# A change to a kernel

A Trainium2 kernel in Tile for eight cores. Each change is traced through the code before it is run; then its result is given, and at the end why.

## The reference

~~~python
import jax, jax.numpy as jnp
from jax import lax
import numpy as np
D_MODEL = 1024
BATCH = 1
SEQ = 1024
DEPTH = 1
D_MIX = D_MODEL
D_A = D_MIX // 2
D_B = D_MIX - D_A
HEADS_A = 4
HEAD_DIM_A = D_A // HEADS_A
HEADS_B = 8
CHUNK = 128
CONV_B_WIDTH = 31
D_FF = 2816
CONV_F_WIDTH = 3
D_IN = 2 * D_A + 2 * D_B
LN_EPS = 1e-5
DEEPNORM_ALPHA = (2.0 * DEPTH) ** 0.25
DEEPNORM_BETA = (8.0 * DEPTH) ** -0.25
kernel_name = "hybrid_sgu_conformer_convffn_deepnorm"
def _layernorm(x, g, b):
    xf = x.astype(jnp.float32)
    mu = jnp.mean(xf, axis=-1, keepdims=True)
    var = jnp.mean(jnp.square(xf - mu), axis=-1, keepdims=True)
    y = (xf - mu) * lax.rsqrt(var + LN_EPS)
    return (y * g.astype(jnp.float32) + b.astype(jnp.float32)).astype(x.dtype)
def _causal_depthwise_conv(x, w, b):
    k = w.shape[0]
    y = lax.conv_general_dilated(
        x, w[:, None, :].astype(x.dtype), window_strides=(1,),
        padding=[(k - 1, 0)], dimension_numbers=("NWC", "WIO", "NWC"),
        feature_group_count=x.shape[-1])
    return y + b
def setup_float32(seed: int = 0) -> dict:
    key = jax.random.key(0)
    ks = jax.random.split(key, 24)
    f32 = jnp.float32
    nrm = lambda k, shape, s: jax.random.normal(k, shape, f32) * s
    gain = lambda k, shape: 1.0 + nrm(k, shape, 0.02)
    return {
        "x": jax.random.normal(ks[0], (BATCH, SEQ, D_MODEL), f32),
        "w_in": nrm(ks[1], (D_MODEL, D_IN), D_MODEL ** -0.5),
        "b_in": nrm(ks[2], (D_IN,), 0.02),
        "ln_a_g": gain(ks[3], (HEADS_A, HEAD_DIM_A)),
        "ln_a_b": nrm(ks[4], (HEADS_A, HEAD_DIM_A), 0.02),
        "w_spatial": nrm(ks[5], (HEADS_A, CHUNK, CHUNK), CHUNK ** -0.5),
        "b_spatial": gain(ks[6], (HEADS_A, CHUNK)),
        "conv_b_w": nrm(ks[7], (CONV_B_WIDTH, D_B), CONV_B_WIDTH ** -0.5),
        "conv_b_b": nrm(ks[8], (D_B,), 0.02),
        "ln_b_g": gain(ks[9], (D_B,)),
        "ln_b_b": nrm(ks[10], (D_B,), 0.02),
        "w_out": nrm(ks[11], (D_MIX, D_MODEL), D_MIX ** -0.5 * DEEPNORM_BETA),
        "b_out": nrm(ks[12], (D_MODEL,), 0.02),
        "ln1_g": gain(ks[13], (D_MODEL,)),
        "ln1_b": nrm(ks[14], (D_MODEL,), 0.02),
        "w_up": nrm(ks[15], (D_MODEL, 2 * D_FF), D_MODEL ** -0.5),
        "conv_f_w": nrm(ks[16], (CONV_F_WIDTH, 2 * D_FF), CONV_F_WIDTH ** -0.5),
        "conv_f_b": nrm(ks[17], (2 * D_FF,), 0.02),
        "w_down": nrm(ks[18], (D_FF, D_MODEL), D_FF ** -0.5 * DEEPNORM_BETA),
        "ln2_g": gain(ks[19], (D_MODEL,)),
        "ln2_b": nrm(ks[20], (D_MODEL,), 0.02),
    }
def _token_mixing(x, w_in, b_in, ln_a_g, ln_a_b, w_spatial, b_spatial,
                  conv_b_w, conv_b_b, ln_b_g, ln_b_b, w_out, b_out):
    bsz, seq, _ = x.shape
    n_chunks = seq // CHUNK
    h = x @ w_in + b_in
    za, zb = h[..., :2 * D_A], h[..., 2 * D_A:]
    za = jax.nn.gelu(za, approximate=False)
    u, v = za[..., :D_A], za[..., D_A:]
    v = _layernorm(v.reshape(bsz, seq, HEADS_A, HEAD_DIM_A), ln_a_g, ln_a_b)
    v = v.reshape(bsz, n_chunks, CHUNK, HEADS_A, HEAD_DIM_A)
    causal = jnp.tril(jnp.ones((CHUNK, CHUNK), dtype=w_spatial.dtype))
    ws = w_spatial * causal
    sv = jnp.einsum("hts,bcshd->bcthd", ws, v) + b_spatial.T[None, None, :, :, None]
    y_a = u * sv.reshape(bsz, seq, D_A)
    a_b, g_b = zb[..., :D_B], zb[..., D_B:]
    yb = a_b * jax.nn.sigmoid(g_b)
    yb = _causal_depthwise_conv(yb, conv_b_w, conv_b_b)
    y_b = jax.nn.silu(_layernorm(yb, ln_b_g, ln_b_b))
    y = jnp.concatenate([y_a, y_b], axis=-1)
    return y @ w_out + b_out
def _conv_ffn(x, w_up, conv_f_w, conv_f_b, w_down):
    h = _causal_depthwise_conv(x @ w_up, conv_f_w, conv_f_b)
    gate, val = h[..., :D_FF], h[..., D_FF:]
    return (jax.nn.silu(gate) * val) @ w_down
def reference_float32(x, w_in, b_in, ln_a_g, ln_a_b, w_spatial, b_spatial, conv_b_w, conv_b_b,
              ln_b_g, ln_b_b, w_out, b_out, ln1_g, ln1_b, w_up, conv_f_w, conv_f_b,
              w_down, ln2_g, ln2_b):
    for _ in range(DEPTH):
        mix = _token_mixing(x, w_in, b_in, ln_a_g, ln_a_b, w_spatial, b_spatial,
                            conv_b_w, conv_b_b, ln_b_g, ln_b_b, w_out, b_out)
        x = _layernorm(DEEPNORM_ALPHA * x + mix, ln1_g, ln1_b)
        ffn = _conv_ffn(x, w_up, conv_f_w, conv_f_b, w_down)
        x = _layernorm(DEEPNORM_ALPHA * x + ffn, ln2_g, ln2_b)
    return x
_first_inputs = setup_float32
def setup_float32(seed=0):
    import zlib
    import numpy as np
    out = dict(_first_inputs(seed))
    spreads = {}
    factors = {'b_in': 6.759,
     'ln_a_g': 8.0,
     'ln_a_b': 8.0,
     'b_spatial': 8.0,
     'conv_b_b': 7.041,
     'ln_b_g': 8.0,
     'ln_b_b': 8.0,
     'b_out': 3.441,
     'ln1_b': 2.753,
     'conv_f_b': 7.042,
     'ln2_g': 2.835,
     'ln2_b': 2.95}
    for name, (base, spread) in spreads.items():
        noise = np.random.default_rng([zlib.crc32(name.encode()), seed]).standard_normal(out[name].shape)
        drawn = base * np.exp(spread * noise) if base else spread * noise
        out[name] = __import__('jax').numpy.asarray(drawn.astype(out[name].dtype))
    for name, factor in factors.items():
        out[name] = (out[name] * factor).astype(out[name].dtype)
    return out
_narrow_inputs = setup_float32
def setup_float32(seed=0):
    out = dict(_narrow_inputs(seed))
    wider = {'ln_a_g': 8.09,
     'ln_a_b': 8.6,
     'b_spatial': 5.33,
     'ln_b_g': 4.86,
     'ln_b_b': 4.64,
     'b_out': 3.39,
     'ln2_g': 3.15,
     'ln2_b': 3.19}
    for name, times in wider.items():
        mean = out[name].mean()
        out[name] = (mean + times * (out[name] - mean)).astype(out[name].dtype)
    return out
_drawn_inputs = setup_float32
def setup_float32(seed=0):
    import zlib
    import numpy as np
    out = dict(_drawn_inputs(seed))
    spreads = {}
    factors = {}
    for name, (base, spread) in spreads.items():
        noise = np.random.default_rng([zlib.crc32(name.encode()), seed]).standard_normal(out[name].shape)
        drawn = base * np.exp(spread * noise) if base else spread * noise
        out[name] = __import__('jax').numpy.asarray(drawn.astype(out[name].dtype))
    for name, factor in factors.items():
        out[name] = (out[name] * factor).astype(out[name].dtype)
    return out
def setup_inputs():
    return {k: jnp.asarray(v).astype(jnp.bfloat16) for k, v in setup_float32(0).items()}
def reference(**inputs):
    out = reference_float32(**{k: v.astype(jnp.float32) for k, v in inputs.items()})
    return jax.tree.map(lambda v: v.astype(jnp.bfloat16), out)
~~~

## The kernel

This version passes the check below. Parts that the changes do not touch are left out, as marked.

~~~python
import numpy as np
import ml_dtypes
import concourse.bass as bass
import concourse.tile as tile
from contextlib import ExitStack
from concourse import mybir
from concourse.libnrt import PhysicalAddress, logical_to_physical_core_id
from concourse.kernels.custom_comms.operand import get_peer_info
BF = mybir.dt.bfloat16
F32 = mybir.dt.float32
ALU = mybir.AluOpType
ACTF = mybir.ActivationFunctionType
ALPHA = 2.0 ** 0.25
EPS = 1e-5
G8 = [list(range(8))]
DFF = 2816
FF = 352
FFB = [(0, 128), (128, 128), (256, 96)]
RT2 = 0.7071067811865476
SHARD8 = ("core_a", "core_b", "hbm")
def input_shard_spec():
    return {"w_down": (SHARD8, None), "x": (None, SHARD8, None)}
def _consts():
    bf = ml_dtypes.bfloat16
    eye = np.eye(128, dtype=np.float32)
    hi = np.float32(np.float32(ALPHA).astype(bf))
    lo = np.float32(np.float32(ALPHA - float(hi)).astype(bf))
    tri = np.triu(np.ones((128, 128), np.float32))
    sel = np.zeros((128, 2, 32), np.float32)
    comb = np.zeros((128, 128), np.float32)
    for p in range(128):
        for s in range(2):
            sel[p, s, 16 * s + p % 16] = 1.0
        comb[p, p % 32::32] = 0.25
    dm = np.tile(np.eye(32, dtype=np.float32), (4, 1))
    pm = np.zeros((128, 4, 36), np.float32)
    for i in range(4):
        for s in range(31):
            pm[s, i, 30 - s + i] = 1.0
    early = np.concatenate([eye, dm, pm.reshape(128, 144)], axis=1)
    rest = np.concatenate([hi * eye, lo * eye, tri, comb, sel.reshape(128, 64)], axis=1)
    return early.astype(bf), rest.astype(bf)
class _InOrder:
    def __init__(self, tc, eng):
        self._tc, self._eng = tc, eng
    def __getattr__(self, name):
        fn = getattr(self._eng, name)
        def call(*a, **k):
            ins = fn(*a, **k)
            self._tc.keep_in_program_order(ins)
            return ins
        return call
def kernel(tc, ins, outs):
    nc = tc.nc
    full = lambda h: h[tuple(slice(None) for _ in h.shape)]
    ins = {k: full(v) for k, v in ins.items()}
    outf = full(outs[0]).flatten_outer_dims()
    x = ins["x"].flatten_outer_dims()
    eye_c, rest_c = _consts()
    eye_d = nc.inline_tensor(eye_c, name="eyed")
    rest_d = nc.inline_tensor(rest_c, name="restd")
    T, V, A, G, S = (_InOrder(tc, e) for e in (nc.tensor, nc.vector, nc.scalar, nc.gpsimd, nc.sync))
    with ExitStack() as st:
        P = st.enter_context(tc.tile_pool(name="p", bufs=1))
        W2 = st.enter_context(tc.tile_pool(name="w2", bufs=3))
        PS = st.enter_context(tc.tile_pool(name="ps", bufs=8, space=bass.MemoryType.PSUM))
        def bank(dt=F32):
            return PS.tile([128, 512 if dt == F32 else 1024], dt, tag="b", name="bank")
        def sb(shape, dt=BF, name=None, tag=None):
            return P.tile(shape, dt, name=name, tag=tag or name)
# ... lines 71 to 78 stand in the diff
        S.dma_start(out=xs[:], in_=x[:, :])
        early = sb([128, 304], BF, "early")
        ident, dmask, perm = early[:, 0:128], early[:, 128:160], early[:31, 160:304]
        A.dma_start(out=early[:], in_=eye_d[:, :])
        pid = nc.partition_id()
        hv = pid % 2
# ... lines 85 to 91 stand in the diff
        def send(dst, src, sem, wait=None, **kw):
            inc = cc.remote_dma_broadcast_einops(dst, src, remote_sem=sems[sem], **kw)
            tc.keep_in_program_order(cc.last_trigger)
            cc.wait_inc(sems[sem], inc, acquire=[dst if wait is None else wait])
        w_in = ins["w_in"].rearrange("(k p) n -> p k n", p=128)
        wzb = sb([128, 8, 2, 64], BF, "wzb")
        for ag in (1, 0):
            S.dma_start(out=wzb[:, :, ag, :], in_=w_in[:, :, bass.ds(pid * 64 + 1024 + 512 * ag, 64)])
        wv = [sb([128, 4, 128], BF, f"wv{i}") for i in range(2)]
        load_wv = lambda i: S.dma_start(out=wv[i][:], in_=w_in[:, 4 * i:4 * i + 4, bass.ds(head * 128 + 512, 128)])
        load_wv(0)
        zz = sb([128, 512], BF, "zz")
        V.memset(zz[:], 0.0)
        ones = sb([1, 512], BF, "ones")
        V.memset(ones[:], 1.0)
        bi = ins["b_in"].rearrange("(q c) -> q c", c=512).rearrange("(o q) c -> o q c", o=1)
        bag = sb([1, 2, 64], BF, "bag")
        A.dma_start(out=bag[:], in_=bi[:, 2:4, bass.ds(pid * 64, 64)])
        tp = sb([31, 64], BF, "tp")
        G.dma_start(out=tp[:], in_=ins["conv_b_w"][:, bass.ds(pid * 64, 64)])
        buv = sb([1, 2, 128], BF, "buv")
        A.dma_start(out=buv[:], in_=bi[:, 0:2, bass.ds(head * 128, 128)])
        dsc = sb([1, 8], F32, "dsc")
        V.memset(dsc[:], 0.0)
        A.activation(dsc[:, 0:4], dsc[:, 4:8], ACTF.Sigmoid)
        mhalf = sb([128, 4], F32, "mhalf")
        V.memset(mhalf[:], -0.5)
        yb = sb([128, 2, 264], BF, "yb")
        V.memset(yb[:, :, 0:8], 0.0)
        def dummy(n):
            d = bank()
            for _ in range(n):
                T.matmul(d[:], zz[:, 0:128], zz[:], start=True, stop=True)
        PC = [(0, 2), (2, 2), (4, 2), (6, 2)]
        where = {k: (i, k - k0) for i, (k0, n) in enumerate(PC) for k in range(k0, k0 + n)}
        for i, (k0, n) in enumerate(PC):
            b = bank(BF)
            for q in range(n):
                T.transpose(b[:, q * 128:(q + 1) * 128], xs[:, (k0 + q) * 128:(k0 + q + 1) * 128], ident)
            xsT = sb([128, n * 128], BF, f"xsT{i}")
            V.tensor_copy(xsT[:], b[:, 0:n * 128])
            send(xin[i][:].rearrange("p (r f) -> p r f", r=8), xsT[:], S_X + i, wait=xin[i][:],
                 repeat="R p f -> S p R f")
        V.tensor_copy(wv[1][0:1, 0, 0:1], xsT[0:1, 0:1])
        load_wv(1)
        wu = sb([128, 8, 128], BF, "wu")
        S.dma_start(out=wu[:], in_=w_in[:, :, bass.ds(head * 128, 128)])
        wsn = sb([128, 128], BF, "wsn")
        S.dma_start(out=wsn[:], in_=ins["w_spatial"][bass.ds(head, 1), :, :].rearrange("o t s -> t (o s)"))
        rest = sb([128, 576], BF, "rest")
        ahi, alo, tri, comb = (rest[:, i * 128:(i + 1) * 128] for i in range(4))
        sel = rest[:, 512:576]
        S.dma_start(out=rest[:], in_=rest_d[:, :])
        wo = [sb([128, 4, 1024], BF, f"wo{i}") for i in range(2)]
        def load_wo(i, h):
            S.dma_start(out=wo[i][:, 2 * h:2 * h + 2, :], in_=w_out_v[:, 4 * i + 2 * h:4 * i + 2 * h + 2, :])
# ... lines 148 to 155 stand in the diff
        V.memset(one2[:], 1.0)
        pg, pa, pv, pu = bank(), bank(), bank(), bank()
        W = [sb([128, 36, 32], BF, f"W{g}") for g in range(2)]
        def bias_zb():
            for ag, ps in ((1, pg), (0, pa)):
                for grp in range(2):
                    for i in range(4):
                        T.matmul(ps[32 * i:32 * i + 32, grp * 256:(grp + 1) * 256], bag[:, ag, grp * 32:(grp + 1) * 32],
                                 ones[:, 0:256], start=False, stop=False, skip_group_check=True,
                                 tile_position=(0, 32 * i))
        def conv_taps():
            b = bank()
            for g in range(2):
                for i in range(4):
                    T.matmul(b[32 * i:32 * i + 32, g * 64:g * 64 + 36], tp[:, g * 32:(g + 1) * 32],
                             perm[:, i * 36:(i + 1) * 36], start=(g == 0), stop=True, skip_group_check=True,
                             tile_position=(0, 32 * i))
            Vt = sb([128, 2, 36], BF, "Vt")
            V.tensor_copy(Vt[:], b[:, 0:128].rearrange("p (g r) -> p g r", g=2)[:, :, 0:36])
            for g in range(2):
                V.tensor_tensor(W[g][:], Vt[:, g, :].unsqueeze(2).broadcast_to([128, 36, 32]),
                                dmask.unsqueeze(1).broadcast_to([128, 36, 32]), ALU.mult)
        dummy(6)
        def blk(k):
            i, q = where[k]
            return xin[i], q * 128, PC[i][1] * 128
        def mm_zb(k):
            t, o, w = blk(k)
            xt = t[:].rearrange("p (r f) -> p r f", r=8)
            for ag, ps in ((1, pg), (0, pa)):
                for grp in range(2):
                    for i in range(4):
                        T.matmul(ps[32 * i:32 * i + 32, grp * 256:(grp + 1) * 256],
                                 wzb[:, k, ag, grp * 32:(grp + 1) * 32], xt[:, :, o + i:o + 128:4],
                                 start=(k == 0 and grp == 0), stop=(k == 7), skip_group_check=True,
                                 tile_position=(0, 32 * i))
        def mm_v(k):
            t, o, w = blk(k)
            for c in range(4):
                T.matmul(pv[:, c * 128:(c + 1) * 128], t[:, bass.ds(hv * (4 * w) + (c * w + o), 128)],
                         wv[k // 4][:, k % 4, :], start=(k == 0 and c == 0), stop=(k == 7), skip_group_check=True)
        def mm_u(k):
            t, o, w = blk(k)
            xt = t[:].rearrange("p (r f) -> p r f", r=8)
            T.matmul(pu[:], wu[:, k, :], xt[:, bass.ds(hv * 4, 4), o:o + 128],
                     start=(k == 0), stop=False, skip_group_check=True)
        mm_zb(0)
        mm_zb(1)
        bias_zb()
        mm_v(0)
        mm_v(1)
        conv_taps()
        mm_zb(2)
        mm_zb(3)
        for c in range(4):
            T.matmul(pv[:, c * 128:(c + 1) * 128], ones[:, 0:128], buv[:, 1, :], start=False, stop=False,
                     skip_group_check=True)
        mm_v(2)
        mm_zb(4)
        mm_zb(5)
        mm_v(3)
        mm_zb(6)
        mm_zb(7)
# ... lines 219 to 221 left out
        wup = [sb([128, 8, FF], BF, f"wup{i}") for i in range(2)]
        wd = [sb([128, 1024], BF, f"wd{i}") for i in range(3)]
        g2b = sb([128, 2, 256], BF, "g2b")
        def load_up():
            for h in range(2):
                for i in range(2):
                    S.dma_start(out=wup[i][:, 4 * h:4 * h + 4, :],
                                in_=w_up[:, 4 * h:4 * h + 4, bass.ds(pid * FF + i * DFF, FF)])
        def load_down():
            for i, (o, n) in enumerate(FFB):
                S.dma_start(out=wd[i][:n, :], in_=ins["w_down"][o:o + n, :])
            for i, nm in enumerate(("ln2_g", "ln2_b")):
                for c in range(4):
                    S.dma_start(out=g2b[32 * c:32 * c + 32, i, :],
                                in_=ins[nm][256 * c:256 * c + 256].partition_broadcast(32))
        rcb = sb([1, 2, 4, 32], BF, "rcb")
        src = ins["conv_b_b"].rearrange("(o c) -> o c", o=1)[:, bass.ds(pid * 64, 64)].rearrange("o (g c) -> o g c", g=2)
        G.dma_start(out=rcb[:], in_=src.unsqueeze(2).broadcast_to([1, 2, 4, 32]))
        gab = sb([128, 2, 128], BF, "gab")
        for i, nm in enumerate(("ln_a_g", "ln_a_b")):
            G.dma_start(out=gab[:, i, :], in_=ins[nm][bass.ds(head, 1), :].broadcast_to([128, 128]))
        rbs = sb([1, 128], BF, "rbs")
        G.dma_start(out=rbs[:], in_=ins["b_spatial"][bass.ds(head, 1), :])
        rbo = sb([1, 1024], BF, "rbo")
        G.dma_start(out=rbo[:], in_=ins["b_out"].rearrange("(o c) -> o c", o=1))
        gbb = sb([128, 512], BF, "gbb")
        G.dma_start(out=gbb[:], in_=ins["ln_b_g"].partition_broadcast(128))
        rlb = sb([1, 512], BF, "rlb")
        G.dma_start(out=rlb[:], in_=ins["ln_b_b"].rearrange("(o c) -> o c", o=1))
        xoT = sb([128, 8, 128], BF, "xoT")
        vr = sb([16, 128], BF, "vr")
        fr = sb([4, 2, FF], BF, "fr")
        G.dma_start(out=vr[0:8, :], in_=ins["ln1_g"].rearrange("(r c) -> r c", c=128))
        G.dma_start(out=vr[8:16, :], in_=ins["ln1_b"].rearrange("(r c) -> r c", c=128))
        G.dma_start(out=fr[0:3, :, :], in_=ins["conv_f_w"].rearrange("j (g c) -> j g c", g=2)[:, :, bass.ds(pid * FF, FF)])
        G.dma_start(out=fr[3:4, :, :], in_=ins["conv_f_b"].rearrange("(o g c) -> o g c", o=1, g=2)[:, :, bass.ds(pid * FF, FF)])
        for k in range(8):
            t, o, w = blk(k)
            for h in range(2):
                G.tensor_copy(xoT[:, k, 64 * h:64 * h + 64],
# ... lines 262 to 265 left out
        for hh in range(2):
            ms = slice(128 * hh, 128 * hh + 128)
            A.activation(sg[:, :, ms], pg3[:, :, ms], ACTF.Sigmoid)
            V.tensor_tensor(yb[:, :, 8 + 128 * hh:136 + 128 * hh], pa3[:, :, ms], sg[:, :, ms], ALU.mult)
        ev = sb([128, 512], F32, "ev")
        A.activation(ev[:], pv[:], ACTF.Erf, scale=RT2)
        def conv_b(hh):
            pc = bank()
            T.matmul(pc[:, 0:256], ones[:, 0:128], rcb[:].rearrange("o g j c -> o (g j c)"), start=True, stop=False,
                     skip_group_check=True)
            for g in range(2):
                for e in range(9):
                    o0 = 128 * hh + 8 - e
                    T.matmul(pc[:, g * 128:(g + 1) * 128], yb[:, g, o0:o0 + 128],
                             W[g][:, 4 * e:4 * e + 4, :].rearrange("p j c -> p (j c)"),
                             start=False, stop=(e == 8), skip_group_check=True)
            A.copy(cs[hh][:].rearrange("q j (g c) -> q g j c", g=2),
                   pc[:, 0:256].rearrange("q (g j c) -> q g j c", g=2, j=4))
            send(rybt[64 * hh:64 * hh + 64, :, :], cs[hh][:], S_CB + hh,
                 rearrange="R (S m) j c -> S (m j) R c", sizes={"m": 16})
        conv_b(0)
        vg = sb([128, 4, 128], F32, "vg")
        V.scalar_tensor_tensor(vg[:].rearrange("p h d -> p (h d)"), ev[:], 1.0, pv[:], ALU.add, ALU.mult)
        s6 = sb([128, 4, 6], F32, "s6a")
        mva = sb([128, 4, 2], F32, "mva")
        for c in range(4):
            V.bn_stats(s6[:, c, :], vg[:, c, :])
        for c in range(4):
            V.bn_aggr(mva[:, c, :], s6[:, c, :])
        ra = sb([128, 4], F32, "ra")
        V.tensor_scalar(ra[:], mva[:, :, 1], 4 * EPS, None, ALU.add)
        G.tensor_tensor(ra[:], ra[:], mhalf[:], ALU.pow)
        conv_b(1)
        A.copy(wo[0][0:1, 0, 0:1], cs[1][0:1, 0, 0:1])
        load_wo(0, 0)
        load_wo(0, 1)
        vm = sb([128, 4, 128], BF, "vm")
        for c in range(4):
            V.scalar_tensor_tensor(vm[:, c, :], vg[:, c, :], mva[:, c, 0:1], gab[:, 0, :], ALU.subtract, ALU.mult)
        wsT = sb([128, 128], BF, "wsT")
        b = bank(BF)
        T.transpose(b[:, 0:128], wsn[:], ident)
        V.tensor_tensor(wsT[:], b[:, 0:128], tri, ALU.mult)
        for k in range(8):
            mm_u(k)
        T.matmul(pu[:], buv[:, 0, :], ones[:], start=False, stop=True, skip_group_check=True)
        uT = sb([128, 512], BF, "uT")
        A.activation(uT[:], pu[:], ACTF.Gelu)
        A.activation(dsc[:, 0:4], dsc[:, 4:8], ACTF.Silu)
        psv = bank()
        psv3 = psv[:].rearrange("p (c t) -> p c t", c=4)
        T.matmul(psv3, ones[:, 0:128], rbs[:].unsqueeze(1).broadcast_to([1, 4, 128]), start=True, stop=False,
                 skip_group_check=True)
        T.matmul(psv3, gab[:, 1, :], wsT[:].unsqueeze(1).broadcast_to([128, 4, 128]), start=False, stop=False,
                 skip_group_check=True)
        wsr = sb([128, 4, 128], BF, "wsr")
        for c in range(4):
            V.tensor_scalar(wsr[:, c, :], wsT[:], ra[:, c:c + 1], None, ALU.mult)
            T.matmul(psv[:, c * 128:(c + 1) * 128], vm[:, c, :], wsr[:, c, :], start=False, stop=True,
                     skip_group_check=True)
        ybf = rybt[:].rearrange("p r c -> p (r c)")
        s6 = W2.tile([128, 6], F32, name="s6b")
        mv = W2.tile([128, 2], F32, name="mvb")
        rb = W2.tile([128, 1], F32, name="rb")
        V.bn_stats(s6[:], ybf)
        V.bn_aggr(mv[:], s6[:])
        V.tensor_scalar(rb[:], mv[:, 1:2], EPS, None, ALU.add)
        G.tensor_tensor(rb[:], rb[:], mhalf[:, 0:1], ALU.pow)
        cm = sb([128, 512], BF, "cm")
        V.scalar_tensor_tensor(cm[:], ybf, mv[:, 0:1], gbb[:], ALU.subtract, ALU.mult)
        cn = sb([128, 512], BF, "cn")
        V.tensor_scalar(cn[:], cm[:], rb[:], None, ALU.mult)
        ya = sb([128, 512], BF, "ya")
        V.tensor_tensor(ya[:], uT[:], psv[:], ALU.mult)
        send(ryat[:], ya[:], S_YA, rearrange="R p (S t) -> S p R t", sizes={"t": 64})
# ... lines 341 to 347 stand in the diff
                k = hf * 4 + q
# ... lines 349 to 381 stand in the diff
                T.matmul(po[hf][:, c0:c1], yaT[:, k, :], wo[0][:, k, hf * 512 + c0:hf * 512 + c1],
                         start=False, stop=(k == 3), skip_group_check=True)
        s12 = W2.tile([128, 3, 6], F32, name="s12")
        for i, (hf, c0, c1) in enumerate(quarters):
            V.bn_stats(s12[:, i, :], po[hf][:, c0:c1])
        mv = W2.tile([128, 2], F32, name="mv1")
        r1 = W2.tile([128, 1], F32, name="r1")
        nb = W2.tile([128, 1], F32, name="nb")
        V.bn_aggr(mv[:], s12[:].rearrange("p a b -> p (a b)"))
        V.tensor_scalar(r1[:], mv[:, 1:2], EPS, None, ALU.add)
# ... lines 392 to 398 stand in the diff
        def norm(i, c0, c1):
            src = po[c0 // 512][:, c0 % 512:(c1 - 1) % 512 + 1]
            if i in (1, 3, 4):
                A.activation(xn[:, c0:c1], src, ACTF.Identity, bias=nb[:], scale=r1[:])
            else:
                V.tensor_scalar(xn[:, c0:c1], src, mv[:, 0:1], r1[:], ALU.subtract, ALU.mult)
        norm(0, 0, 128)
        norm(1, 128, 256)
        for i, (k0, n) in enumerate(X1P):
            b = bank(BF)
            for q in range(n):
                k = k0 + q
                T.transpose(b[:, q * 128:(q + 1) * 128], xn[:, k * 128:(k + 1) * 128], ident)
            for q in range(n):
                k = k0 + q
                cl = slice(q * 128, (q + 1) * 128)
                if k % 2 == 0:
                    V.tensor_scalar(x1s[i][:, cl], b[:, cl], vT[:, k:k + 1], vT[:, 8 + k:9 + k], ALU.mult, ALU.add)
# ... lines 417 to 422 stand in the diff
        load_down()
        cbf = sb([128, 128], F32, "cbf")
# ... lines 425 to 469 stand in the diff
                for c in range(2):
                    T.matmul(pp[c][:], gT[hf][b][:n, s * 128:(s + 1) * 128], wd[b][:n, c * 512:(c + 1) * 512],
                             start=(b == 0), stop=(b == 2))
        def down_out(hf, s, pp, engs):
            sl = hf * 4 + s
            sd = W2.tile([128, 1024], BF, name="sd")
            for c in range(2):
                if engs[c] == "a":
                    A.mul(sd[:, c * 512:(c + 1) * 512], pp[c][:], 1.0 / ALPHA)
                else:
                    V.tensor_scalar(sd[:, c * 512:(c + 1) * 512], pp[c][:], 1.0 / ALPHA, None, ALU.mult)
            send(parts[sl][:], sd[:], S_PT + sl, rearrange="R (S t) c -> S (R t) c", sizes={"t": 16})
        RND = [(0, 0, 2), (0, 2, 2), (1, 0, 2), (1, 2, 1), (1, 3, 1)]
        def fin_res(r):
            hf, s0, n = RND[r]
            pf = bank()
            for kk in range(2):
                for c in range(4):
                    i, o = x1w[2 * c + kk]
                    o += hf * 64 + 32 * (s0 // 2)
                    T.matmul(pf[32 * c:32 * c + 32, kk * 128:(kk + 1) * 128], x1s[i][:, o:o + 32], ident,
                             start=(kk == 0), stop=False, skip_group_check=True, tile_position=(0, 32 * c))
            T.matmul(pf[:, 257:258], one2[:], eps2[:], start=False, stop=False, skip_group_check=True)
            return pf
        def fin_sum(r, pf):
            hf, s0, n = RND[r]
            for s in range(s0, s0 + n):
                for c in range(4):
                    T.matmul(pf[32 * c:32 * c + 32, 0:256], sel[:, 32 * (s % 2):32 * (s % 2) + 32],
                             parts[hf * 4 + s][:, 256 * c:256 * c + 256],
                             start=False, stop=(s == s0 + n - 1), skip_group_check=True, tile_position=(0, 32 * c))
        def fin_stats(r, pf):
            s6 = W2.tile([128, 6], F32, name="s6f")
            mv = W2.tile([128, 2], F32, name="mvf")
            V.bn_stats(s6[:], pf[:, 0:256])
            V.bn_aggr(mv[:], s6[:])
            V.scalar_tensor_tensor(mv[:, 1:2], mv[:, 0:1], mv[:, 0:1], mv[:, 1:2], ALU.mult, ALU.add)
            return mv
        def fin_comb(pf, mv):
            T.matmul(pf[:, 256:258], cbf[:], mv[:], start=False, stop=True, skip_group_check=True)
            T.matmul(pf[:, 258:259], ncbf[:], mv[:, 0:1], start=False, stop=True, skip_group_check=True)
        def fin_var(pf):
            m = W2.tile([128, 1], F32, name="mf")
            V.tensor_scalar(m[:], pf[:, 256:257], pf[:, 258:259], pf[:, 257:258], ALU.mult, ALU.add)
            G.tensor_tensor(m[:], m[:], mhalf[:, 0:1], ALU.pow)
            o1 = W2.tile([128, 256], F32, name="o1")
            V.scalar_tensor_tensor(o1[:], pf[:, 0:256], pf[:, 256:257], g2b[:, 0, :], ALU.subtract, ALU.mult)
# ... lines 517 to 612 stand in the diff
        f4 = fin_res(4)
        fin_sum(2, f2)
        m2 = fin_stats(2, f2)
        fin_sum(3, f3)
        m3 = fin_stats(3, f3)
        fin_comb(f2, m2)
        v2 = fin_var(f2)
        fin_comb(f3, m3)
        v3 = fin_var(f3)
        fin_o(o_r[0][:], *v2)
        gather_p2p(1, o_r[0][:])
        fin_sum(4, f4)
        m4 = fin_stats(4, f4)
        fin_o(o_r[1][:], *v3)
        gather_p2p(2, o_r[1][:])
        fin_comb(f4, m4)
# ... lines 629 to 635 stand in the diff
~~~

## The check

Each version is built for the chip and then run in the instruction-level simulator with its race detector on. The run must end, and the outputs must be finite and agree with the reference within bounds. A version can fail by a data race, a semaphore race, a deadlock, NaN or inf, wrong values, a read of memory that it has not written, or a refusal by the build. The simulator fills memory that was never written with NaN and refuses most reads of bytes that still belong to an earlier tile. Tile gives a tile its slot at its first write; tiles of one tag take their slots in the order in which the code first writes them, while other ready work may be reordered; a deadlock over slots is found when the kernel is built.

## Change 1, to the kernel above

~~~diff
--- before.py
+++ after.py
@@ -71,8 +71,7 @@
         xin = [sb([128, n], BF, f"xin{i}") for i, n in enumerate((2048, 2048, 2048, 2048))]
         x1all = [sb([128, 8, n], BF, f"x1all{i}") for i, n in enumerate((128, 128, 256, 256, 256))]
         parts = [sb([128, 1024], BF, f"part{i}") for i in range(8)]
-        gall = sb([128, 8, 2, 256], BF, "gall")
-        gath = [gall] + [t[:].rearrange("p (n f) -> p n f", n=8) for t in xin[:3]]
+        gath = [nc.dram_tensor(f"gath{i}", [8, 64 if i == 0 else 32, 1024], BF)[:, :, :] for i in range(4)]
         rybt = sb([128, 8, 64], BF, "rybt")
         ryat = sb([128, 8, 64], BF, "ryat")
         xs = sb([128, 1024], BF, "xs")
@@ -85,7 +84,7 @@
         head = pid // 2
         cc = st.enter_context(tc.collective(
             replica_groups=G8,
-            shared_outs=[t[:] for t in xin + x1all + parts + [gall, rybt, ryat]],
+            shared_outs=[t[:] for t in xin + x1all + parts + [rybt, ryat]] + gath,
             sems=26))
         sems = list(cc.sems)
         S_X, S_CB, S_YA, S_X1, S_PT, S_G = 0, 5, 7, 8, 13, 21
@@ -148,8 +147,6 @@
         w_out_v = ins["w_out"].rearrange("(k p) n -> p k n", p=128)
         load_wo(1, 0)
         load_wo(1, 1)
-        for r in range(2):
-            V.memset(gall[:, :, r, :], 0.0)
         eps2 = sb([1, 1], F32, "eps2")
         V.memset(eps2[:], EPS / (ALPHA * ALPHA))
         one2 = sb([1, 128], F32, "one2")
@@ -341,7 +338,8 @@
         V.tensor_copy(wup[0][0:1, 0, 0:1], ya[0:1, 0:1])
         load_up()
         po = [bank(), bank()]
-        for hf in range(2):
+        pb = bank()
+        def residual(hf):
             T.matmul(po[hf][:], ones[:, 0:128], rbo[:, hf * 512:(hf + 1) * 512], start=True, stop=False,
                      skip_group_check=True)
             for q in range(4):
@@ -349,33 +347,35 @@
                 for a in (ahi, alo):
                     T.matmul(po[hf][:, q * 128:(q + 1) * 128], xoT[:, k, :], a,
                              start=False, stop=False, skip_group_check=True)
-        pb = bank()
         for bk in range(4):
             T.matmul(pb[:, bk * 128:(bk + 1) * 128], rlb[:, bk * 128:(bk + 1) * 128], ones[:, 0:128],
                      start=(bk == 0), stop=False, skip_group_check=True)
+        residual(0)
+        for bk in range(4):
+            T.matmul(pb[:, bk * 128:(bk + 1) * 128], cn[:, bk * 128:(bk + 1) * 128], ident, start=False, stop=True,
+                     skip_group_check=True)
+        yT = sb([128, 512], BF, "yT")
+        for h in range(2):
+            A.activation(yT[:, 256 * h:256 * h + 256], pb[:, 256 * h:256 * h + 256], ACTF.Silu)
+        residual(1)
         yaT = ryat[:].rearrange("p (h f) t -> p h (f t)", h=4)
         b = bank(BF)
         T.transpose(b[:, 0:16], vr[:], ident[:16, :16])
         vT = sb([128, 16], F32, "vT")
         fT = sb([128, 6, 4], F32, "fT")
-        b2 = bank(BF)
-        for gv in range(2):
-            for q, (o, n) in enumerate(FFB):
-                i = gv * 3 + q
-                T.transpose(b2[:n, i * 4:i * 4 + 4], fr[:, gv, o:o + n], ident[:4, :4])
+        b2 = bank()
+        for i, gv, o, n, p in ((0, 0, 0, 128, 0), (1, 0, 128, 128, 0), (3, 1, 0, 128, 0), (4, 1, 128, 128, 0),
+                               (2, 1, 256, 64, 0), (2, 0, 256, 64, 64),
+                               (5, 0, 320, 32, 0), (5, 0, 320, 32, 32), (5, 1, 320, 32, 64), (5, 1, 320, 32, 96)):
+            T.matmul(b2[p:p + n, i * 4:i * 4 + 4], fr[:, gv, o:o + n], ident[:4, :4], start=(i == 0), stop=True,
+                     skip_group_check=True, tile_position=(0, p))
         V.tensor_copy(vT[:], b[:, 0:16])
-        V.tensor_copy(fT[:96, :, :], b2[:96, 0:24].rearrange("p (i j) -> p i j", j=4))
-        for i in (0, 3):
-            V.tensor_copy(fT[96:128, i:i + 2, :], b2[96:128, i * 4:i * 4 + 8].rearrange("p (i j) -> p i j", j=4))
-        for bk in range(4):
-            T.matmul(pb[:, bk * 128:(bk + 1) * 128], cn[:, bk * 128:(bk + 1) * 128], ident, start=False, stop=True,
-                     skip_group_check=True)
-        yT = sb([128, 512], BF, "yT")
-        A.activation(yT[:], pb[:], ACTF.Silu)
-        for hf in range(2):
-            for k in range(4):
-                T.matmul(po[hf][:], yT[:, k * 128:(k + 1) * 128], wo[1][:, k, hf * 512:hf * 512 + 512],
-                         start=False, stop=False, skip_group_check=True)
+        V.tensor_copy(fT[:].rearrange("p i j -> p (i j)"), b2[:, 0:24])
+        for kp in range(2):
+            for hf in range(2):
+                for k in (2 * kp, 2 * kp + 1):
+                    T.matmul(po[hf][:], yT[:, k * 128:(k + 1) * 128], wo[1][:, k, hf * 512:hf * 512 + 512],
+                             start=False, stop=False, skip_group_check=True)
         quarters = [(0, 0, 512), (1, 0, 256), (1, 256, 512)]
         for hf, c0, c1 in quarters:
             for k in range(4):
@@ -392,7 +392,7 @@
         G.tensor_tensor(r1[:], r1[:], mhalf[:, 0:1], ALU.pow)
         V.scalar_tensor_tensor(nb[:], mv[:, 0:1], -1.0, r1[:], ALU.mult, ALU.mult)
         xn = sb([128, 1024], BF, "xn")
-        dummy(4)
+        dummy(7)
         X1P = [(0, 1), (1, 1), (2, 2), (4, 2), (6, 2)]
         x1s = [sb([128, n * 128], BF, f"x1s{i}") for i, (k0, n) in enumerate(X1P)]
         x1w = {k: (i, (k - k0) * 128) for i, (k0, n) in enumerate(X1P) for k in range(k0, k0 + n)}
@@ -417,6 +417,7 @@
                 else:
                     A.activation(x1s[i][:, cl], b[:, cl], ACTF.Identity, bias=vT[:, 8 + k:9 + k], scale=vT[:, k:k + 1])
             send(x1all[i][:], x1s[i][:], S_X1 + i, repeat="R p f -> S p R f")
+            dummy(2 if i < 4 else 0)
             if i < 3:
                 norm(i + 2, 256 * (i + 1), 256 * (i + 2))
         V.tensor_copy(wd[0][0:1, 0:1], x1s[4][0:1, 0:1])
@@ -425,45 +426,43 @@
         G.tensor_copy(cbf[:], comb)
         ncbf = sb([128, 128], F32, "ncbf")
         G.tensor_scalar(ncbf[:], comb, -1.0, None, ALU.mult)
-        dummy(8)
         gTb = sb([128, 6, 512], BF, "gTb")
         gT = [[gTb[:, h * 3 + b, :] for b in range(3)] for h in range(2)]
         hbig = [sb([128, 6, 514], BF, f"hbig{i}") for i in range(2)]
         V.memset(hbig[0][:, :, 0:2], 0.0)
-        def up_mm(ps, gv, b, hf, k):
-            o, n = FFB[b]
+        def up_mm(ps, parts_, hf, k):
             i, c = x1w[k]
-            T.matmul(ps[:n, :], wup[gv][:, k, o:o + n], x1all[i][:, :, c + hf * 64:c + hf * 64 + 64],
-                     start=(k == 0), stop=(k == 7))
-        def evac(ps, gv, b, hf):
-            n = FFB[b][1]
-            c = gv * 3 + b
+            for p, gv, o, n, h in parts_:
+                h = hf if h is None else h
+                T.matmul(ps[p:p + n, :], wup[gv][:, k, o:o + n], x1all[i][:, :, c + h * 64:c + h * 64 + 64],
+                         start=(k == 0), stop=(k == 7), skip_group_check=True,
+                         tile_position=(0, p) if n < 128 else None)
+        BLK = {0: [(0, 0, 0, 128, None)], 1: [(0, 0, 128, 128, None)],
+               3: [(0, 1, 0, 128, None)], 4: [(0, 1, 128, 128, None)],
+               2: [(0, 1, 256, 64, None), (64, 0, 256, 64, None)],
+               5: [(0, 0, 320, 32, 0), (32, 0, 320, 32, 1), (64, 1, 320, 32, 0), (96, 1, 320, 32, 1)]}
+        def evac(ps, c, hf):
             h = hbig[hf][:, c, :]
-            A.copy(h[:n, 2:514], ps[:n, :])
-            t = W2.tile([128, 512], BF, name=f"t0{gv}")
-            G.tensor_scalar(t[:n, :], h[:n, 2:514], fT[:n, c, 2:3], fT[:n, c, 3:4], ALU.mult, ALU.add)
-            if hf == 1:
-                A.copy(h[:n, 0:2], hbig[0][:n, c, 512:514])
+            A.copy(h[:, 2:514], ps[:])
+            t = W2.tile([128, 512], BF, name=f"t0{c // 3}")
+            G.tensor_scalar(t[:], h[:, 2:514], fT[:, c, 2:3], fT[:, c, 3:4], ALU.mult, ALU.add)
+            if c == 5:
+                for p in (0, 64):
+                    A.copy(h[p + 32:p + 64, 0:2], h[p:p + 32, 512:514])
+            elif hf == 1:
+                A.copy(h[:, 0:2], hbig[0][:, c, 512:514])
             return t
-        def taps(t, gv, b, hf):
-            n = FFB[b][1]
-            c = gv * 3 + b
+        def taps(t, c, hf):
             h = hbig[hf][:, c, :]
             t1 = W2.tile([128, 512], BF, name="t1")
-            V.scalar_tensor_tensor(t1[:n, :], h[:n, 1:513], fT[:n, c, 1:2], t[:n, :], ALU.mult, ALU.add)
-            t2 = W2.tile([128, 512], BF, name=f"t2{gv}")
-            V.scalar_tensor_tensor(t2[:n, :], h[:n, 0:512], fT[:n, c, 0:1], t1[:n, :], ALU.mult, ALU.add)
+            V.scalar_tensor_tensor(t1[:], h[:, 1:513], fT[:, c, 1:2], t[:], ALU.mult, ALU.add)
+            t2 = W2.tile([128, 512], BF, name=f"t2{c // 3}")
+            V.scalar_tensor_tensor(t2[:], h[:, 0:512], fT[:, c, 0:1], t1[:], ALU.mult, ALU.add)
             return t2
-        def silu(tg, b):
-            n = FFB[b][1]
-            s = W2.tile([128, 512], BF, name="sl")
-            A.activation(s[:n, :], tg[:n, :], ACTF.Silu)
-            return s
-        def gate(s, tv, b, hf):
-            n = FFB[b][1]
+        def gate(dst, s, tv):
             rr = "p (r s t) -> p s r t"
-            V.tensor_tensor(gT[hf][b][:n, :].rearrange("p (s r t) -> p s r t", s=4, r=8),
-                            s[:n, :].rearrange(rr, r=8, s=4), tv[:n, :].rearrange(rr, r=8, s=4), ALU.mult)
+            V.tensor_tensor(dst.rearrange("p (s r t) -> p s r t", s=4, r=8),
+                            s.rearrange(rr, r=8, s=4), tv.rearrange(rr, r=8, s=4), ALU.mult)
         def down_mm(hf, s, bs, pp):
             for b in bs:
                 o, n = FFB[b]
@@ -517,96 +516,105 @@
             return m, o1
         def fin_o(o, m, o1):
             V.scalar_tensor_tensor(o, o1[:], m[:], g2b[:, 1, :], ALU.mult, ALU.add)
-        def store(r, src):
-            hf, s0, n = RND[r]
-            dst = outf[hf * 512:(hf + 1) * 512, :].rearrange("(n q r) (c f) -> q c r n f", n=8, q=2, c=4)
-            r0 = 16 * (s0 % 2)
-            for c in range(4):
-                p = 32 * c + r0
-                (S if c % 2 == 0 else A).dma_start(out=dst[s0 // 2, c, r0:r0 + 16 * n], in_=src[p:p + 16 * n])
+        def store(i):
+            if i == 0:
+                S.dma_start(out=outf[0:512, :].rearrange("(n r) c -> n r c", n=8), in_=gath[0])
+            else:
+                hf, s0, n = RND[i + 1]
+                dst = outf[hf * 512:(hf + 1) * 512, :].rearrange("(n r) c -> n r c", n=8)
+                r0 = 16 * (s0 % 2)
+                S.dma_start(out=dst[:, 16 * s0:16 * (s0 + n), :], in_=gath[i][:, r0:r0 + 16 * n, :])
         def gather_p2p(i, o):
             g = gath[i]
             for arm in tc.SwitchCoreId([mybir.EngineType.Pool], n=128):
                 me = arm.logical % 8
                 to = PhysicalAddress.from_phys(logical_to_physical_core_id(arm.logical - me, 0), node_id=arm.node_id_4)
                 mask = get_peer_info(arm.pa, to).peer_dma_mask
-                cc.remote_dma(g[:, me], o, remote_sem=sems[S_G + i], pid=to.pnc, routing_id=to.rid,
-                              dma_engine_mask=mask)
+                dst = g[me].rearrange("(q r) (c f) -> c r q f", r=32, c=4)
+                cc.remote_dma(dst, o, remote_sem=sems[S_G + i], pid=to.pnc, routing_id=to.rid, dma_engine_mask=mask)
                 if me == 0:
                     n = 0
                     for p in range(8):
                         pp = PhysicalAddress.from_phys(logical_to_physical_core_id(arm.logical + p, 0), node_id=arm.node_id_4)
                         n += bin(get_peer_info(pp, to).peer_dma_mask).count("1")
-                    cc.wait_inc(sems[S_G + i], n, acquire=[g[:]])
-        banks = {(gv, b): bank() for b in range(3) for gv in range(2)}
-        for k in range(8):
-            for b in range(3):
-                for gv in range(2):
-                    up_mm(banks[gv, b], gv, b, 0, k)
-        pend = None
+                    cc.wait_inc(sems[S_G + i], n, acquire=[g])
+        pend = []
         def flush():
-            nonlocal pend
-            if pend is not None:
-                tg, tv, b, hf = pend
-                gate(silu(tg, b), tv, b, hf)
-                pend = None
-        def block(b, hf, pss):
-            nonlocal pend
-            t0 = [evac(pss[gv], gv, b, hf) for gv in range(2)]
-            t2 = [taps(t0[gv], gv, b, hf) for gv in range(2)]
+            for f in pend:
+                f()
+            pend.clear()
+        def later(f):
             flush()
-            pend = (t2[0], t2[1], b, hf)
-        def up_h1(b):
-            pss = [bank(), bank()]
-            for gv in range(2):
-                for k in range(8):
-                    up_mm(pss[gv], gv, b, 1, k)
+            pend.append(f)
+        def pair(b, hf, pss):
+            t0 = [evac(pss[i], b + 3 * i, hf) for i in range(2)]
+            t2 = [taps(t0[i], b + 3 * i, hf) for i in range(2)]
+            def fin():
+                s = W2.tile([128, 512], BF, name="sl")
+                A.activation(s[:], t2[0][:], ACTF.Silu)
+                gate(gT[hf][b], s[:], t2[1][:])
+            later(fin)
+        def packed(c, hf, ps):
+            t2 = taps(evac(ps, c, hf), c, hf)
+            def fin():
+                s = W2.tile([128, 512], BF, name="sl")
+                if c == 2:
+                    A.activation(s[0:64, :], t2[64:128, :], ACTF.Silu)
+                    gate(gT[hf][2][0:64], s[0:64, :], t2[0:64, :])
+                else:
+                    A.activation(s[64:128, :], t2[0:64, :], ACTF.Silu)
+                    gate(gT[0][2][64:96], s[64:96, :], t2[64:96, :])
+                    gate(gT[1][2][64:96], s[96:128, :], t2[96:128, :])
+            later(fin)
+        def up(cs_, hf, ks=range(8), pss=None):
+            pss = [bank() for _ in cs_] if pss is None else pss
+            for c, ps in zip(cs_, pss):
+                for k in ks:
+                    up_mm(ps, BLK[c], hf, k)
             return pss
-        block(0, 0, [banks[0, 0], banks[1, 0]])
-        block(1, 0, [banks[0, 1], banks[1, 1]])
-        p0 = up_h1(0)
-        block(2, 0, [banks[0, 2], banks[1, 2]])
-        p1 = up_h1(1)
-        block(0, 1, p0)
-        p2 = up_h1(2)
-        block(1, 1, p1)
+        p4 = [bank() for _ in range(4)]
+        for k in range(6):
+            up((0, 3, 1, 4), 0, (k,), p4)
+        up((0, 3, 1, 4), 0, (6, 7), p4)
+        px = up((2,), 0)
+        pair(0, 0, p4[0:2])
+        pr = up((5,), 0)
+        pair(1, 0, p4[2:4])
+        q0 = up((0, 3), 1)
+        packed(2, 0, px[0])
+        packed(5, 0, pr[0])
+        q1 = up((1, 4), 1)
+        pair(0, 1, q0)
+        qx = up((2,), 1)
+        pair(1, 1, q1)
+        packed(2, 1, qx[0])
         def down(hf, s, engs):
             pp = [bank(), bank()]
             down_mm(hf, s, range(3), pp)
             down_out(hf, s, pp, engs)
-        block(2, 1, p2)
         down(0, 0, "aa")
+        down(0, 1, "aa")
         flush()
-        down(0, 1, "aa")
         down(0, 2, "aa")
         down(0, 3, "aa")
-        pp0, pp1 = [bank(), bank()], [bank(), bank()]
-        down_mm(1, 0, (0, 1), pp0)
-        down_mm(1, 1, (0, 1), pp1)
+        down(1, 0, "aa")
         f0 = fin_res(0)
-        f1 = fin_res(1)
-        down_mm(1, 0, (2,), pp0)
-        down_out(1, 0, pp0, "aa")
-        down_mm(1, 1, (2,), pp1)
-        down_out(1, 1, pp1, "aa")
         fin_sum(0, f0)
         m0 = fin_stats(0, f0)
+        down(1, 1, "aa")
+        fin_comb(f0, m0)
+        v0 = fin_var(f0)
+        f1 = fin_res(1)
         fin_sum(1, f1)
         m1 = fin_stats(1, f1)
-        pp2 = [bank(), bank()]
-        down_mm(1, 2, range(3), pp2)
-        down_out(1, 2, pp2, "aa")
-        fin_comb(f0, m0)
-        v0 = fin_var(f0)
-        pp3 = [bank(), bank()]
-        down_mm(1, 3, range(3), pp3)
+        oo = sb([128, 2, 256], BF, "oo")
+        fin_o(oo[:, 0, :], *v0)
+        down(1, 2, "aa")
         fin_comb(f1, m1)
         v1 = fin_var(f1)
-        oo = sb([128, 2, 256], BF, "oo")
-        fin_o(oo[:, 0, :], *v0)
-        down_out(1, 3, pp3, "av")
         fin_o(oo[:, 1, :], *v1)
         gather_p2p(0, oo[:])
+        down(1, 3, "av")
         o_r = [sb([128, 256], BF, f"o{i}") for i in range(3)]
         f2 = fin_res(2)
         f3 = fin_res(3)
@@ -629,7 +637,5 @@
         v4 = fin_var(f4)
         fin_o(o_r[2][:], *v4)
         gather_p2p(3, o_r[2][:])
-        store(0, gall[:, :, 0, :])
-        store(1, gall[:, :, 1, :])
-        for i in range(3):
-            store(2 + i, gath[1 + i])
+        for i in range(4):
+            store(i)
~~~

### Trace

1. The diff in order.
 - `gath` becomes four DRAM tensors, `[8,64,1024]` and three `[8,32,1024]`. `gall` and its memsets go, and `shared_outs` changes to match.
 - `po`/`pb` work is reordered through `residual(hf)`, and `yT` is made in two halves.
 - `b2` becomes fp32 and is filled by ten matmuls. `fT` takes one full copy.
 - The `yT` matmuls run in pairs of k.
 - Dummies become `dummy(7)` and `dummy(2 if i < 4 else 0)`; `dummy(8)` goes.
 - `up_mm`, `evac`, `taps` and `gate` work on packed 128-row blocks (`BLK`).
 - `store` and `gather_p2p` use DRAM row layout.
 - The schedule of up, down and final rounds is rewritten.

2. `pb`, `po`. The four `rlb` matmuls start only at `bk == 0`. The Trainium skill (PSUM) says that a first matmul clears the written bits of the whole 2 KiB bank over its quadrants, so bk 1 to 3 overwrite and the later `cn` matmuls add. `po[hf]` starts with a full 512-column bias, and every later one has `start=False` up to `k == 3`. Both `yT` halves are written before k = 0..3 read them. The sums are the same as before.

3. `b2`. Does the full read `b2[:, 0:24]` meet unwritten words? Blocks i = 0, 1, 3, 4 write 128 rows. Block 2 writes rows 0-63 (value) and 64-127 (gate). Block 5 writes four groups of 32. All 24 columns times 128 rows are covered. The i = 0 start covers all four quadrants and comes first. The operands are `fr[:, gv, o:o+n]` (4 rows) and a 4x4 identity, and the output is fp32 at partition p, equal to the column tile. Legal and complete.

4. `up_mm`. For block 5 at k = 0 there are four starts, at p = 0, 32, 64, 96, with n = 32. Each clears its own quadrant only, so no start wipes a neighbour. At k = 7 the last adds land. For block 2 the starts cover quadrants 0-1 and 2-3. Features: o = 256, n = 64 and o = 320, n = 32 end at 352 = FF. Each matmul moves 8 x 64 = 512 columns, one bank.

5. Conv carry. `hbig[0][:, :, 0:2]` is zeroed. For c = 5, rows 0-31 are gate half 0, 32-63 gate half 1, 64-95 value half 0 and 96-127 value half 1. The copies `h[p + 32:p + 64, 0:2]` from `h[p:p + 32, 512:514]` with p = 0, 64 put the half-0 tail before half 1. Other blocks take the tail from `hbig[0]`, which evac of half 0 wrote. `fT` rows carry the same arrangement as `BLK`.

6. Gating. c = 2: `s[0:64]` = silu of gate rows 64-127, multiplied with value rows 0-63, into `gT[hf][2][0:64]`. c = 5: `s[64:128]` = silu of rows 0-63; rows 64-95 go to `gT[0][2]` and rows 96-127 to `gT[1][2][64:96]`. Each V instruction has both SBUF inputs on one start quadrant, (0,0), (64,64), (96,96), so the hang pattern in the Trainium skill's VectorE page does not arise; only the output starts elsewhere. Rows 0-95 of both halves are written, and `down_mm` reads n = 96.

7. Are the deferred `fin` calls run before `down_mm`? `packed(2,0)` is flushed by `packed(5,0)`, that one by `pair(0,1)`, that by `pair(1,1)`, and that by `packed(2,1)`. The last is flushed by `flush()` after `down(0,1)`. `down(0,*)` needs only half 0 pieces, and `down(1,0)` comes after the flush. Ordered in program text, so the tracked dependencies see writes first.

8. PSUM slots. `p4` 4, `px` 1, `pr` 1, `q0` 2: eight. `q1` follows the printed evacuation of `p4[0:2]` and needs two freed. `qx` follows `pair(0,1)`. In the X1 loop `po` holds 2, and each trip takes one `b` and one dummy; slots come from a free pool, so the long-lived `po` does not block them. `dummy(0)` calls `bank()` and never writes, so it takes no slot.

9. W2 tags (3 slots). `t20`, `t21`: the pending pair plus the new one makes two of each. `sl` lives within one `fin`. `mf` and `o1`: v0 is consumed before v1 is made; v2 and v3 are alive together, then v4. They fit.

10. Cross-core waiting. `gather_p2p(0)` now precedes `down(1,3)`. On core 0 it may wait for all cores' round 0 and 1 outputs. Those need parts 0 to 3, sent by `down(0,0..3)` earlier on each core. Part 7 is not needed. No cycle.

11. Gather layout. `g[me].rearrange("(q r) (c f) -> c r q f")` gives [4,32,2,256], and source `oo` is [128,2,256] with p = 32c + r. Element order agrees. For i >= 1, q = 1: [4,32,1,256] against [128,256]. Does the builder accept different ranks? Counts are equal (65536 and 32768); the library's acceptance rule is not printed, so nothing here shows a refusal.

12. Store rows. i = 0: rows 0-511 as n x 64, row 32q + r: correct. i = 1: s0 = 0, rows 0-31. i = 2: s0 = 2, rows 32-47 from `[:, 0:16]`. i = 3: s0 = 3, rows 48-63 from `[:, 16:32]`. All rows of half 1 are covered once. On core 0 `wait_inc(..., acquire=[g])` names the same tensor that the store reads, and g is in `shared_outs`, as for the SBUF buffers before.

13. Who writes `gath` on cores 1 to 7? Destination `to` is the core with `me == 0`; elsewhere nothing writes it, and the `gall` memset is gone. `store(i)` still runs there and would copy unwritten DRAM into that core's own output. Before, those cores stored zeros and leftover `xin` values, which are not the reference, so the comparison can only concern core 0's output. A plain copy computes nothing with such bytes. Whether the simulator objects to that copy is the one open point.

14. Weighing. Arithmetic, packing, slots and order close. The riskiest access is the store from DRAM `gath`: on core 0 it is closed by `acquire=[g]`, while on the other cores it reads unwritten bytes into an output that cannot be compared. The forecast is a pass, with a complaint over those unwritten bytes or over the mixed-rank remote DMA as the main risk.

Verdict before the run: it passes the check (chance of passing: 62 in 100).

### Result

The version produced NaN or inf.

~~~text
concourse.bass_interp.WorkerFailure: Worker process crashed during simulation: 2 (exit code 1), 3 (exit code 1), 4 (exit code 1), 6 (exit code 1), 7 (exit code 1), 8 (exit code 1)
Worker 2 raised bass_rust.NonfiniteError: gath0 has 524288 nan elements, 100%
(The other workers' errors are in this exception's `raised`, and on stderr.)
~~~

## Trying a fix

Step 13 found it: `gather_p2p` fills `gath` only on the core with `me == 0`. Worker 2's `gath0`, 8 x 64 x 1024 = 524288 elements, is 100% NaN at `store(0)`. `gath1` to `gath3` share the slip; all four need local zeros, as `gall` had.

~~~diff
--- before.py
+++ after.py
@@ -148,4 +148,7 @@
         load_wo(1, 0)
         load_wo(1, 1)
+        for t in gath:
+            z = t.rearrange("n (a b) (h f) -> (n a) (b h) f", a=16, h=2)
+            S.dma_start(out=z, in_=zz[:].unsqueeze(1).broadcast_to([128, z.shape[1], 512]))
         eps2 = sb([1, 1], F32, "eps2")
         V.memset(eps2[:], EPS / (ALPHA * ALPHA))
~~~

Four DMAs write zeros from `zz` over every element: [128, 8, 512] for `gath0` and [128, 4, 512] for the rest, so every core's store reads finite bytes. They use no new SBUF. The main risk is on core 0, where the zeroing has to be ordered before the peers' writes into DRAM, as the `gall` memset was; a repeated SBUF source or the mixed-rank remote DMA might also be refused. A pass is more likely. Chance of passing: 70 in 100.

The patched version passed the check.

The run confirms that local zeros in all four tensors pass the check, race detector included; the version was not run on a chip. It only quiets the check: seven cores still store bytes that are no result. "all four need local zeros" is too strong: any finite bytes would do, as `xin` held before. No run shows which order keeps core 0's fill ahead of the peers' rows. Nothing of the change is given up.

## Why change 1 failed

The rule that decides is in the check: memory never written holds NaN, and a version can fail by NaN or inf; the message names `gath0`, which the store reads, not an output. Only the `me == 0` arm announces a count; the join pads the others up to it, so elsewhere the store's wait brings no data. Before the change, `V.memset(gall[:, :, r, :], 0.0)` and the `xin` sends had left finite bytes on all cores.

On a chip only the checker objects: those cores would copy leftover DRAM bytes into outputs that the earlier version already filled with zeros and old `xin` data.

The trace in hindsight. Step 13 reached the place: "nothing writes it, and the `gall` memset is gone". It then set the fact aside with "A plain copy computes nothing with such bytes" and called the simulator's view open. It was not open: the check states that memory never written holds NaN and that outputs must be finite, and `store(i)` copies those bytes into `outf` outside any `me == 0` test. That the comparison likely concerns core 0 alone says nothing about finiteness. Step 14 then named this very read as a risk and still forecast a pass. Its other risk, the mixed-rank remote DMA, did not come true: the patched version keeps that DMA and passed.

Step 10 is also wrong in its mechanism: `cc.wait_inc` by default executes nothing and holds no engine, so core 0 does not wait at `gather_p2p(0)`. Its later accesses to the acquired `g`, here the store, wait. The conclusion that no cycle arises is unaffected.

To carry over. When a gather buffer moves to fresh memory and its initialising memset goes, list its writers on each core separately: a core that only sends must not store from a buffer that is filled only on the receiving core, because the simulator holds NaN there.
